# A change to a kernel

A Trainium2 kernel in raw Bass. Each change is traced through the code before it is run; then its result is given, and at the end why.

## The inputs

From the reference program:

~~~python
D_MODEL = 1024
BATCH = 1
SEQ = 512
DEPTH = 1
DEC_BATCH = 8
DEC_SEQ = 16
PAST_LEN = 1024
CHUNK = 64
GLA_BLOCK = 16
EPS = 1e-6
SSD_HEADS = 16
SSD_HEAD_DIM = 64
SSD_INNER = SSD_HEADS * SSD_HEAD_DIM
SSD_GROUPS = 2
SSD_STATE = 128
SSD_CONV = 4
SSD_CONV_DIM = SSD_INNER + 2 * SSD_GROUPS * SSD_STATE
GLA_HEADS = 4
GLA_DK = 128
GLA_DV = 256
GLA_RANK = 16
GLA_TAU = 16.0
ML_HEADS = 4
ML_DK = 256
ML_DV = 256
ML_INNER = ML_HEADS * ML_DV
FFN_HIDDEN = -(-8 * D_MODEL // (3 * 256)) * 256
IN_SPLITS = (SSD_INNER, SSD_CONV_DIM, SSD_HEADS,
             GLA_HEADS * GLA_DK, GLA_HEADS * GLA_DK, GLA_HEADS * GLA_DV,
             GLA_HEADS * GLA_DV, GLA_RANK,
             ML_HEADS * ML_DK, ML_HEADS * ML_DK, ML_INNER,
             ML_HEADS, ML_HEADS, ML_INNER,
             3 * D_MODEL)
IN_DIM = sum(IN_SPLITS)
kernel_name = 'gated_parallel_ssd_gla_mlstm_stream_step'
~~~

The reference program's inputs, by name, type and shape:

~~~text
x_prompt: float32 [1, 512, 1024]
x_sample: float32 [8, 16, 1024]
c_prompt: float32 [1, 1024]
c_sample: float32 [8, 1024]
state_ssd_conv: float32 [1, 8, 3, 1536]
state_ssd: float32 [1, 8, 16, 64, 128]
state_gla: float32 [1, 8, 4, 128, 256]
state_mlstm_c: float32 [1, 8, 4, 256, 256]
state_mlstm_n: float32 [1, 8, 4, 256]
state_mlstm_m: float32 [1, 8, 4]
w_ada: float32 [1, 1024, 6144]
b_ada: float32 [1, 6144]
g_pre_mix: float32 [1, 1024]
g_post_mix: float32 [1, 1024]
g_pre_ffn: float32 [1, 1024]
g_post_ffn: float32 [1, 1024]
w_in: float32 [1, 1024, 12840]
ssd_conv_w: float32 [1, 4, 1536]
ssd_conv_b: float32 [1, 1536]
ssd_dt_bias: float32 [1, 16]
ssd_a_log: float32 [1, 16]
ssd_d: float32 [1, 16]
ssd_norm: float32 [1, 1024]
gla_w_gate: float32 [1, 16, 512]
gla_b_gate: float32 [1, 512]
gla_norm: float32 [1, 1024]
ml_b_i: float32 [1, 4]
ml_b_f: float32 [1, 4]
ml_b_o: float32 [1, 1024]
ml_norm: float32 [1, 1024]
b_branch: float32 [1, 3072]
w_br_ssd: float32 [1, 1024, 1024]
w_br_gla: float32 [1, 1024, 1024]
w_br_ml: float32 [1, 1024, 1024]
w_out: float32 [1, 1024, 1024]
w_ffn_gate: float32 [1, 1024, 2816]
w_ffn_up: float32 [1, 1024, 2816]
w_ffn_down: float32 [1, 2816, 1024]
~~~

## The kernel

This version passes the check below. Parts that the changes do not touch are left out, as marked.

~~~python
from contextlib import ExitStack
import numpy as np
import concourse.bass as bass
from concourse import mybir
F32 = mybir.dt.float32
F32R = mybir.dt.float32r
BF16 = mybir.dt.bfloat16
ALU = mybir.AluOpType
ACT = mybir.ActivationFunctionType
AX = mybir.AxisListType.X
P = 128
D = 1024
KT = D // P
SEQ, DEC_B, DEC_S = 512, 8, 16
T = SEQ + DEC_B * DEC_S
NT = T // P
NPT = SEQ // P
# ... lines 18 to 22 left out
GLA_H, GLA_K, GLA_V, RANK = 4, 128, 256, 16
# ... lines 24 to 34 left out
SMALL = 40
# ... lines 36 to 54 left out
        same = seg[:, None] == seg[None, :]
# ... lines 56 to 74 left out
    def sb(self, name, shape, dt=F32):
        return self.stack.enter_context(self.nc.sbuf_tensor(self.tag + name, shape, dt))
# ... lines 77 to 102 left out
def rows_of(ap, n):
    return ap.partition_broadcast(n)
# ... lines 105 to 110 left out
        last = nc.tensor.matmul(acc[j * 32:(j + 1) * 32, :], c_t[:, k, :], w[:, j * CB:(j + 1) * CB],
                                start=(k == 0), stop=(k == KT - 1))
    return last
def add_row(nc, out, col, ident, stop):
    return nc.tensor.matmul(out, over(col, 1, P), ident, start=False, stop=stop, is_transpose=True)
# ... lines 116 to 124 left out
        if self.shared is None or name in self.single:
# ... lines 126 to 150 left out
    def __init__(self, kind, how, pieces, dst=0, units=None, mate=None):
        self.kind, self.how, self.pieces, self.dst, self.mate = kind, how, pieces, dst, mate
        self.n_units = units or (4 if kind == "CM" else NT)
class Projection:
    RING, WIDE_RING = 4, 3
    ALONE, BOTH = (0, 4), (1, 2, 3)
    TM = ("copy_tm", "silu_tm", "bias_tm")
# ... lines 158 to 162 left out
        E = m.sem
# ... lines 164 to 189 left out
    def tabulate(self):
        U, N = len(self.units), len(self.chunks)
        self.first, self.final = [None] * N, [None] * N
        self.ring, self.nth, self.bank, self.rank = [], [], [], []
# ... lines 194 to 212 left out
        self.blocks, self.free_at, held, at = {}, {}, [None] * 8, None
# ... lines 214 to 271 left out
        before = [k for k in range(n) if self.slot[k] == s]
# ... lines 273 to 281 left out
    def split_hi(self, act, n, q):
# ... lines 283 to 293 left out
        self.nc.scalar.activation(hi[:, k, 0:w], raw[:, k, 0:w], ACT.Copy).then_inc(self.hi_done, 1)
# ... lines 295 to 310 left out
    def block(self, part, n, q):
        own = self.blocks[n, q]
        flat = part[:].rearrange("p s k c -> p (s k c)")[:, own[0] * 512:(own[-1] + 1) * 512]
        return flat if self.chunks[n].how == "down" else flat.rearrange("p (k c) -> p k c", k=4)
    def block_hi(self, act, n, q):
# ... lines 316 to 320 left out
        self.nc.scalar.activation(self.block(self.hi, n, q), self.block_source(n, q), ACT.Copy).then_inc(self.hi_done, 1)
# ... lines 322 to 337 left out
    def multiply(self, pe, u, part=None):
# ... lines 339 to 400 left out
    def act_unit(self, act, u, part=None):
# ... lines 402 to 416 left out
        if c.how in self.CM:
# ... lines 418 to 420 left out
            if c.how == "copy_cm":
                nc.scalar.activation(out, acc[:, 0:HALF], ACT.Copy).then_inc(read, 1)
# ... lines 423 to 426 left out
        elif c.how in ("copy_tm", "silu_tm"):
# ... lines 428 to 431 left out
            if c.how == "copy_tm":
                nc.scalar.activation(out, acc, ACT.Copy).then_inc(read, 1)
            else:
                nc.scalar.activation(out, acc, ACT.Tanh, scale=0.5).then_inc(self.tanh_done, 1)
# ... lines 436 to 450 left out
    def act_late(self, act, u):
        how = self.how(u)
        if how == "bias_tm":
            out = self.tm_slot(u)
            self.evicted(act, u)
            self.nc.scalar.activation(out, out, ACT.Tanh, scale=0.5).then_inc(self.biased, 1)
# ... lines 457 to 479 left out
    def dve_unit(self, dve, u, part=None):
# ... lines 481 to 574 left out
class Head(Stage):
# ... lines 576 to 578 left out
        self.nc, self.m, self.mx, self.ident, self.proj, self.conv = nc, m, mx, consts("ident"), proj, conv
# ... lines 580 to 586 left out
        self.bias, self.rows = m.sb("bias", [P, CB]), m.sb("rows", [P, CB])
# ... lines 588 to 595 left out
    def sp_start(self, sp):
        E = self.m.sem
# ... lines 598 to 603 left out
        for h in range(2):
            for k in range(KT):
                sp.dma_start(self.half(self.w[:, k], h), self.half(self.w_k[:, k, 0:QW], h)).then_inc(self.w_in(h, k), 16)
                if h == 0 and k == 1:
                    for g in range(QUADS):
                        rows = self.b_ada[0, 0:QW].rearrange("(a h g c) -> a g h c", a=2, h=2, g=2)[g // 2, g % 2]
                        sp.dma_start(self.bias[g * 32:(g + 1) * 32, :].rearrange("p (h c) -> p h c", h=2),
                                     rows_of(rows, 32)).then_inc(E("b_in"), 16)
# ... lines 612 to 614 left out
    def act_start(self, act):
        E, nc = self.m.sem, self.nc
# ... lines 617 to 632 left out
        for h in range(2):
            act.wait_ge(E("cols"), h + 1)
            for part, k in self.ORDER[h]:
# ... lines 636 to 639 left out
                else:
                    at = (slice(None), k, slice(0, HALF) if part == 0 else slice(HALF, SEQ))
                    bias, scale = self.mods[:, 0, k, 0:1], self.mods[:, 1, k, 0:1]
# ... lines 643 to 651 left out
        E, nc, stat = self.m.sem, self.nc, self.stat
# ... lines 653 to 661 left out
        E, nc = self.m.sem, self.nc
# ... lines 663 to 677 left out
            nc.vector.tensor_tensor(self.rows[:, own], self.product_out(h), self.bias[:, own], ALU.add).then_inc(E("rows"), 1)
# ... lines 679 to 719 left out
        E, nc = self.m.sem, self.nc
# ... lines 721 to 762 left out
        pe.wait_ge(self.m.sem("rows"), h + 1)
# ... lines 764 to 773 left out
class Convolution(Stage):
# ... lines 775 to 779 left out
        self.nc, self.m, self.ident, self.mx = nc, m, consts("ident"), mx
# ... lines 781 to 783 left out
        self.rows, self.bias_rows = early_rows[0:NR, 0:XBC], early_rows[0:8 * KT, XBC:XBC + P]
# ... lines 785 to 787 left out
        self.sums = m.sb("sums", [P, 2, T])
# ... lines 789 to 791 left out
        self.flat = mx[:].rearrange("p b n -> p (b n)")
        E = m.sem
# ... lines 794 to 827 left out
    def take(self, act, c, half, acc, read):
        nc, s = self.nc, c % 2
        if half == 0:
            if c >= 2:
                act.wait_ge(self.summed, c - 1)
            nc.scalar.activation(self.raw_p[:, s, HIST:HIST + HALF], acc[:, 0:HALF], ACT.Copy).then_inc(read, 1)
# ... lines 834 to 836 left out
        nc.scalar.activation(self.raw_s[:, s, :, HIST:], acc[:, cut:HALF].rearrange("p (b t) -> p b t", b=DEC_B),
                             ACT.Copy).then_inc(read, 1)
# ... lines 839 to 844 left out
        raw_p, raw_s, sums, tail = self.raw_p, self.raw_s, self.sums, self.tail
# ... lines 846 to 877 left out
        at = self.bank(c) * 512
# ... lines 879 to 888 left out
        at = self.bank(c) * 512
# ... lines 890 to 911 left out
class Ssd(Stage):
    H, N, G, HG = SSD_H, SSD_N, 2, SSD_H // 2
    LAST = NT - 1
# ... lines 915 to 922 left out
        self.nc, self.m, self.consts, self.mx, self.row_scratch = nc, m, consts, mx, row_scratch
        self.x_tm, self.b_tm, self.bc_cm, self.small_tm = keep[0], keep[1], keep[2], small_tm
        self.pm, self.params, self.y_out, self.z_landed = pm, params, y_out, z_landed
        H, G, N = self.H, self.G, self.N
# ... lines 927 to 930 left out
        self.turned, self.row = m.sb("turned", [NT * H, P]), m.sb("row", [P, 2, self.HG, P])
# ... lines 932 to 942 left out
        rows = lambda ap: ap.rearrange("(c a) (g j h) q n -> a g c (h q) j n", a=2, g=G, h=2)
        self.state_rows, self.new_rows = rows(state_in), rows(state_sample)
        self.prompt_rows = state_prompt.rearrange("(j h) q n -> (h q) j n", h=2)
    def heads(self, ap):
        return ap.rearrange("p (h q) -> p h q", q=SSD_P)
# ... lines 948 to 953 left out
        E = self.m.sem
# ... lines 955 to 964 left out
        E = self.m.sem
        sp.wait_ge(E("y_ready"), i + 1)
        sp.dma_start(self.y_out[i * P:(i + 1) * P, :], self.y[:, i % 2]).then_inc(E("y_out%d" % (i % 2)), 16)
    def load_params(self, sp):
        for k, src in enumerate(self.params):
            sp.dma_start(self.par[:, k, :], rows_of(src, P)).then_inc(self.m.sem("par_in"), 16)
# ... lines 971 to 974 left out
    def sp(self, sp, step):
        E, kind = self.m.sem, step[0]
        if step == ("prep", 3):
            sp.wait_ge(E("tail"), 1)
            sp.dma_start(self.row_scratch, self.turned[:]).then_inc(E("par_in"), 16)
            sp.wait_ge(E("par_in"), 64)
# ... lines 981 to 1016 left out
    def act_exps(self, act, i, g, half):
        E, nc = self.m.sem, self.nc
# ... lines 1019 to 1027 left out
        part = self.w[:, g, 4 * half:4 * half + 4, :]
        nc.scalar.activation(part, part, ACT.Exp, scale=-1.0).then_inc(E("dexp"), 1)
    def act_squares(self, act, gi):
        E, i, g = self.m.sem, gi // 2, gi % 2
# ... lines 1032 to 1035 left out
    def act(self, act, step):
        E, nc, sm, kind = self.m.sem, self.nc, self.sm, step[0]
        if step == ("prep", 0):
            act.wait_ge(E("par_in"), 48)
# ... lines 1040 to 1044 left out
            nc.scalar.activation(self.par[:, 1, :], self.par[:, 1, :], ACT.Copy, scale=-1.0).then_inc(E("par"), 1)
# ... lines 1046 to 1048 left out
        elif step == ("prep", 2):
# ... lines 1050 to 1052 left out
            nc.scalar.activation(sm[:, self.EL], self.sums(1), ACT.Exp).then_inc(E("exps"), 1)
# ... lines 1054 to 1068 left out
        elif kind == "s0":
            it = step[1]
            for c, b in enumerate(self.STREAM_BANKS):
# ... lines 1072 to 1074 left out
                nc.scalar.activation(self.s_t[:, c, :], self.mx[:, b, :], ACT.Copy).then_inc(E("s_t"), 1)
# ... lines 1076 to 1083 left out
        E = self.m.sem
        dve.wait_ge(E("dexp"), 2 * (2 * i + g) + half + 1)
        part = self.w[:, g, 4 * half:4 * half + 4, :]
# ... lines 1087 to 1089 left out
        E, i, g = self.m.sem, gi // 2, gi % 2
# ... lines 1091 to 1094 left out
        E, i, g = self.m.sem, gi // 2, gi % 2
# ... lines 1096 to 1102 left out
    def dve_carried(self, dve, gi, bank):
        E, i, g = self.m.sem, gi // 2, gi % 2
        if i >= 2 and g == 0:
            dve.wait_ge(E("y_out%d" % (i % 2)), 16 * (i // 2))
        self.nc.vector.tensor_tensor(self.heads(self.half(self.y[:, i % 2], g)), self.heads(self.mx[:, bank, :]),
                                     self.per_head(i, self.EA, g), ALU.mult).then_inc(E("y0"), 1)
    def dve_state(self, dve, gi):
        E, i, g = self.m.sem, gi // 2, gi % 2
        st = self.half(self.state, g)
        self.nc.vector.tensor_tensor(self.heads(st), self.heads(st), self.per_head(i, self.EL, g), ALU.mult)
# ... lines 1113 to 1116 left out
        E = self.m.sem
# ... lines 1118 to 1122 left out
    def dve(self, dve, step):
        E, nc, sm, kind = self.m.sem, self.nc, self.sm, step[0]
        if step == ("prep", 0):
            nc.vector.memset(self.state[:], 0.0)
            dve.wait_ge(E("par_in"), 48)
            nc.vector.tensor_tensor(sm[:, self.V0], self.small_tm[:, :, RANK:RANK + self.H],
# ... lines 1129 to 1156 left out
        elif kind == "a":
# ... lines 1158 to 1161 left out
            self.nc.vector.tensor_tensor(self.heads(self.half(self.xdt, g)), self.heads(self.half(self.x_tm[:, i], g)),
                                         self.per_head(i, self.DT, g), ALU.mult)
            self.nc.vector.tensor_tensor(self.heads(self.half(self.xd, g)), self.heads(self.half(self.x_tm[:, i], g)),
                                         over(self.par[:, 2, g * self.HG:(g + 1) * self.HG], 2, SSD_P), ALU.mult)
            if g == 0:
                dve.wait_ge(E("scores"), i + 1)
                nc.vector.tensor_tensor(self.sc[:], self.mx[:, 0, 0:self.G * P].rearrange("p (g t) -> p g t", g=self.G),
                                        over(self.consts("tris" if i == self.LAST else "trip"), 1, self.G), ALU.mult)
# ... lines 1170 to 1173 left out
            nc.vector.tensor_tensor(self.heads(self.half(self.xt, g)), self.heads(self.half(self.xdt, g)),
# ... lines 1175 to 1216 left out
        E, nc, sq = self.m.sem, self.nc, self.sq[:, i % 2]
# ... lines 1218 to 1222 left out
        E, kind = self.m.sem, step[0]
# ... lines 1224 to 1228 left out
        E, i, g = self.m.sem, gi // 2, gi % 2
# ... lines 1230 to 1242 left out
    def pe(self, pe, step):
        E, nc, sm, kind = self.m.sem, self.nc, self.sm, step[0]
        H, cut, mx = self.H, NPT * self.H, self.mx
        flat = lambda ap: ap.rearrange("p t h -> p (t h)")
        if step == ("prep", 1):
            pe.wait_ge(E("da"), 1)
            nc.tensor.matmul(mx[:, 0, 0:cut], self.consts("trip"), flat(sm[:, self.DA, 0:NPT, :]), start=True, stop=True)
            nc.tensor.matmul(mx[:, 0, cut:NT * H], self.consts("tris"), sm[:, self.DA, self.LAST, :], start=True,
                             stop=True).then_inc(E("acum_ps"), 1)
        elif step == ("prep", 2):
            pe.wait_ge(E("acum"), 1)
            nc.tensor.transpose(mx[0:NT * H, 0, 384:512], flat(sm[:, self.AC]), self.consts("ident"))
            nc.tensor.matmul(mx[:, 0, NT * H:NT * H + cut], self.consts("lastp"), flat(sm[:, self.AC, 0:NPT, :]),
# ... lines 1256 to 1258 left out
        elif step == ("prep", 3):
            pe.wait_ge(E("dec_arg"), 1)
            pe.wait_ge(E("exps"), 1)
            nc.tensor.matmul(mx[:, 0, 256:256 + P], self.consts("ones"), flat(self.dec_arg[:]), start=True, stop=True
# ... lines 1263 to 1336 left out
class Gla(Stage):
    H, V, W, LAST = GLA_H, GLA_V, GLA_H * P, NT - 1
    NL = [len(LEVELS)] * NPT + [len([l for l in LEVELS if 2 * l <= DEC_S])]
    BEGIN = [i * (len(LEVELS) + 1) for i in range(NT)]
    SB, NI = 4, 2 * GLA_H
    STEPS = ([("gate", k) for k in range(3)] + [("ln", 0), ("la", 0), ("la", 1)]
             + [("tile", s) for s in range(BEGIN[NT - 1] + NL[NT - 1] + 4)]
             + [("mask", 0)] + [("stream", it) for it in range(NI)] + [("root", 0), ("norm", 0)])
    def __init__(self, nc, m, consts, mx, small_cm, pt, pm, w_gate, b_gate, state_in, state_prompt, state_sample, y_out,
                 landed, gr_landed):
        self.nc, self.m, self.consts, self.mx, self.small_cm = nc, m, consts, mx, small_cm
# ... lines 1348 to 1355 stand in the diff
        self.ex, self.xf = m.sb("ex", [P, 2, H, P]), m.sb("xf", [P, 2, H, P])
        self.att = m.sb("att", [P, 2, H, P])
        self.qg, self.kt, self.kt_tm = m.sb("qg", [P, H, P]), m.sb("kt", [P, H, P]), m.sb("kt_tm", [P, W])
        self.e_last = m.sb("e_last", [P, H, DEC_B])
        self.state = m.sb("state", [P, H, V])
        self.s_in = m.sb("s_in", [P, self.SB, 4, V])
        self.tmp_la = self.s_in[:].rearrange("p s c v -> p (s c v)")[:, 0:NT * W].rearrange("p (t w) -> p t w", t=NT)
        self.q_b, self.k_b = self.xf, self.ex[:].rearrange("p a h t -> p a (h t)")
# ... lines 1364 to 1366 left out
        rows = lambda ap: ap.rearrange("(c a) h k v -> a h k c v", a=2)
        self.state_rows, self.new_rows = rows(state_in), rows(state_sample)
        self.prompt_rows = state_prompt.rearrange("h k v -> k h v")
        self.fb = [sum(n + 2 for n in self.NL[:i]) for i in range(NT)]
        self.lb = [sum(self.NL[:i]) for i in range(NT)]
    def flat(self, ap):
        return ap.rearrange("p h t -> p (h t)")
    def halves(self, ap, l):
        return self.flat(ap).rearrange("p (n a l) -> p n a l", a=2, l=l)
# ... lines 1376 to 1378 left out
        at = lambda c, n=1: slice(32 * c, 32 * (c + n))
# ... lines 1380 to 1384 left out
    def heads(self, ap):
        return ap.rearrange("p (h t) -> p h t", h=self.H)
# ... lines 1387 to 1389 left out
        E = self.m.sem
# ... lines 1391 to 1395 left out
        E, s, tok = self.m.sem, i % 2, slice(i * P, (i + 1) * P)
# ... lines 1397 to 1401 left out
        E, s, tok = self.m.sem, i % 2, slice(i * P, (i + 1) * P)
# ... lines 1403 to 1409 left out
        sp.dma_start(self.s_in[:, s], self.state_rows[it % 2][it // 2]).then_inc(self.m.sem("s_in%d" % s), 16)
    def store_y(self, sp, i):
        E = self.m.sem
        sp.wait_ge(E("y_ready"), i + 1)
        sp.dma_start(self.y_out[i * P:(i + 1) * P, :], self.y[:]).then_inc(E("y_out"), 16)
# ... lines 1415 to 1425 stand in the diff
            self.load(sp, 1)
        elif kind == "tile":
            if step[1] == 0:
                sp.wait_ge(E("la"), NT)
                for it in range(self.SB):
# ... lines 1431 to 1447 left out
                self.load_state(sp, it + 3)
            sp.wait_ge(E("s_new"), it + 1)
            sp.dma_start(self.new_rows[it % 2][it // 2], self.s_in[:, it % self.SB]
                         ).then_inc(E("s_out%d" % (it % self.SB)), 16)
# ... lines 1452 to 1457 stand in the diff
        if i:
            act.wait_ge(E("root"), i)
# ... lines 1460 to 1472 stand in the diff
            self.act_gate(act, self.GATES[step[1] - 1])
        elif kind == "ln":
            self.act_gate(act, self.GATES[2])
            act.drain()
            for t in range(NT):
                nc.scalar.activation(self.tmp_la[:, t], self.tmp_la[:, t], ACT.Ln, bias=1.0).then_inc(E("ln"), 1)
# ... lines 1479 to 1501 stand in the diff
                if t == n + 4 and i < self.LAST:
                    self.act_squares(act, i)
        elif kind == "root":
            self.act_squares(act, self.LAST)
    def pool_root(self, pool, i):
        E, nc, sq = self.m.sem, self.nc, self.sq
# ... lines 1508 to 1511 left out
    def pool(self, pool, step):
        E, nc, kind, W = self.m.sem, self.nc, step[0], self.W
        if kind == "tile":
            for i, t in self.active(step):
                n = self.NL[i]
                if t <= n + 1:
                    j = self.fb[i] + t
                    bc, e = self.bc[:, i % 2], self.ex[:, j % 2]
                    if t == 0:
                        pool.wait_ge(E("bc"), i + 1)
                    if j >= 2:
                        pool.wait_ge(E("factored"), j - 1)
                    if t < n:
                        l = LEVELS[len(LEVELS) - n + t]
                        b, e = self.halves(bc, l), self.halves(e, l)
                        r = b[:, :, 0, l - 1:l].to_broadcast([P, W // (2 * l), l])
                        nc.gpsimd.tensor_tensor(e[:, :, 0, :], r, b[:, :, 0, :], ALU.subtract)
                        nc.gpsimd.tensor_tensor(e[:, :, 1, :], b[:, :, 1, :], r, ALU.subtract)
                    elif t == n:
                        nc.gpsimd.tensor_copy(e, bc)
                    else:
                        w = DEC_S if i == self.LAST else P
                        b = self.flat(bc).rearrange("p (n w) -> p n w", w=w)
                        end = b[:, :, w - 1:w].to_broadcast([P, W // w, w])
                        nc.gpsimd.tensor_tensor(self.flat(e).rearrange("p (n w) -> p n w", w=w), end, b, ALU.subtract)
# ... lines 1537 to 1541 left out
    def dve_factor(self, dve, i, j):
        E, nc, n = self.m.sem, self.nc, self.NL[i]
        f, idx = self.fb[i] + j, self.lb[i] + j
        ex, qk = self.ex[:, f % 2], self.qk[:, i % 2]
        dve.wait_ge(E("ex"), f + 1)
        if j < n:
# ... lines 1548 to 1550 left out
            x, e = self.halves(self.xf[:, idx % 2], l), self.halves(ex, l)
            for a, src in ((0, qk[:, 1]), (1, qk[:, 0])):
                nc.vector.tensor_tensor(x[:, :, a, :], e[:, :, a, :], self.halves(src, l)[:, :, a, :], ALU.mult)
        elif j == n:
            if i:
                dve.wait_ge(E("o_ps"), i)
            nc.vector.tensor_tensor(self.qg[:], ex, qk[:, 0], ALU.mult)
        else:
            if i:
                dve.wait_ge(E("kt_tr"), i)
            nc.vector.tensor_tensor(self.kt[:], ex, qk[:, 1], ALU.mult)
        dve.drain().then_inc(E("factored"), 1)
    def dve_mask(self, dve, i, j):
        E, nc, n = self.m.sem, self.nc, self.NL[i]
# ... lines 1565 to 1568 left out
        nc.vector.copy_predicated(att, over(self.consts("level%d" % l).bitcast(mybir.dt.uint32), 1, self.H),
                                  self.heads(self.mx[:, 2 + idx % 2, :])).then_inc(E("masked"), 1)
# ... lines 1571 to 1573 left out
        E = self.m.sem
# ... lines 1575 to 1582 left out
        dve.drain().then_inc(E("y_ready"), 1)
        dve.drain().then_inc(E("done"), 1)
    def dve(self, dve, step):
        E, nc, kind, H = self.m.sem, self.nc, step[0], self.H
        if kind == "gate":
# ... lines 1588 to 1598 stand in the diff
                nc.vector.scalar_tensor_tensor(self.la[:, t], self.la[:, t], 0.0, self.tmp_la[:, t], ALU.min,
                                               ALU.subtract).then_inc(E("la"), 1)
        elif kind == "tile":
# ... lines 1602 to 1607 stand in the diff
                    nc.vector.memset(self.att[:, i % 2], 0.0)
                    dve.drain()
                    nc.vector.copy_predicated(self.att[:, i % 2], over(self.consts("ident").bitcast(mybir.dt.uint32), 1, H),
                                              self.heads(self.mx[:, 0, :])).then_inc(E("diag_read"), 1)
                if 1 <= t <= n + 2:
# ... lines 1613 to 1615 left out
                if t == n + 4 and i < self.LAST:
                    dve.wait_ge(E("e_last"), i + 1)
                    dve.wait_ge(E("upd"), i + 1)
                    dve.wait_ge(E("o_ps"), i + 1)
                    for h in range(H):
                        last = nc.vector.scalar_tensor_tensor(self.state[:, h, :], self.state[:, h, :],
                                                              self.e_last[:, h, 0:1], self.upd(h), ALU.mult, ALU.add)
# ... lines 1623 to 1625 left out
        elif kind == "mask":
            dve.wait_ge(E("kt_tm"), NT)
            dve.wait_ge(E("e_last"), NT)
# ... lines 1629 to 1636 left out
        elif kind == "stream":
# ... lines 1638 to 1640 left out
            for c in range(4):
                last = nc.vector.scalar_tensor_tensor(s_in[:, c, :], s_in[:, c, :],
                                                      self.e_last[:, h, 2 * c + a:2 * c + a + 1],
                                                      self.mx[:, c, 0:self.V], ALU.mult, ALU.add)
            last.then_inc(E("s_new"), 1)
        elif kind == "norm":
            self.dve_y(dve, self.LAST)
    def pe(self, pe, step):
# ... lines 1649 to 1660 stand in the diff
        elif kind == "stream":
            it = step[1]
            h, a, s = it // 2, it % 2, it % self.SB
            if it:
                pe.wait_ge(E("s_new"), it)
# ... lines 1666 to 1679 left out
    def pe_tile(self, pe, i, t):
        E, nc, n, H = self.m.sem, self.nc, self.NL[i], self.H
        qk, v, ident = self.qk[:, i % 2], self.v[:, i % 2], self.consts("ident")
        if t == 0:
            pe.wait_ge(E("in%d" % (i % 2)), 32 * (i // 2 + 1))
            if i >= 2:
                pe.wait_ge(E("state"), i - 1)
            elif i == 0:
                pe.wait_ge(E("gate"), NT)
            for h in range(H):
                for rows, cols in self.blocks(1):
# ... lines 1691 to 1702 stand in the diff
            if idx >= 2:
                pe.wait_ge(E("masked"), idx - 1)
            x = self.xf[:, idx % 2]
            for h in range(H):
                for rows, cols in self.blocks(LEVELS[len(LEVELS) - n + t - 2]):
                    last = nc.tensor.matmul(self.heads(self.mx[:, 2 + idx % 2, :])[rows, h, cols], x[:, h, rows], x[:, h, cols],
                                            start=True, stop=True)
# ... lines 1710 to 1718 stand in the diff
            last.then_inc(E("kt_tr"), 1)
            pe.wait_ge(E("att"), i + 1)
            if i:
                pe.wait_ge(E("state"), i)
# ... lines 1723 to 1740 left out
class Mlstm(Stage):
    H, V, K, LAST = ML_H, ML_V, ML_K, NT - 1
    V1 = ML_V + 1
    K_SCALE = float(ML_K) ** -0.5
    G, F, MI, WI, EM, WT, DC, DEN, REC = range(9)
    NI = 2 * ML_H
    STREAM_BANKS = (1, 2, 4, 5)
    STEPS = ([("gate", 0), ("gate", 1)]
# ... lines 1749 to 1755 left out
        self.nc, self.m, self.consts, self.masks, self.mx, self.small_tm = nc, m, consts, masks, mx, small_tm
# ... lines 1757 to 1759 left out
        H, V, K, V1 = self.H, self.V, self.K, self.V1
# ... lines 1761 to 1780 left out
        rows = lambda ap: ap.rearrange("(c e) h (a p) k -> e h c p a k", e=2, p=P)
        self.c_rows, self.c_new_rows = rows(c_in), rows(out_sample[0])
    def over(self, eng):
        E = self.m.sem
# ... lines 1785 to 1790 left out
        E, s, tok = self.m.sem, i % 2, slice(i * P, (i + 1) * P)
# ... lines 1792 to 1795 left out
        E = self.m.sem
# ... lines 1797 to 1809 left out
        E = self.m.sem
        sp.wait_ge(E("y_ready"), i + 1)
        sp.dma_start(self.y_out[i * P:(i + 1) * P, :], self.y[:]).then_inc(E("y_out"), 16)
    def sp(self, sp, step):
        E, kind, H = self.m.sem, step[0], self.H
        if step == ("gate", 0):
            for k in range(2):
                sp.dma_start(self.gate_b[:, k * H:(k + 1) * H], rows_of(self.b[k], P)).then_inc(E("par_in"), 16)
# ... lines 1818 to 1837 left out
        elif step == ("turn", 2):
# ... lines 1839 to 1842 left out
            for h in range(H):
                sp.dma_start(self.out_prompt[1][h].rearrange("(a p) -> p a", p=P), self.ct[:, h, :, self.V],
                             allow_slow_non_contiguous=True).then_inc(E("p_out"), 16)
# ... lines 1846 to 1863 left out
    def act_squares(self, act, i):
        E = self.m.sem
# ... lines 1866 to 1868 left out
        for h in range(self.H):
            self.nc.scalar.activation(self.junk[:, h], self.y[:, h * self.V:(h + 1) * self.V], ACT.Square,
                                      scale=self.sm[:, i % 2, self.REC, h:h + 1], accum_out=self.sq[:, 0, h:h + 1])
        act.drain().then_inc(E("squared"), 1)
    def act(self, act, step):
        E, nc, kind, H = self.m.sem, self.nc, step[0], self.H
        if step == ("gate", 0):
            act.wait_ge(E("gates"), 1)
            nc.scalar.activation(self.gt2[:, 0], self.gt[:, :, H:2 * H], ACT.Abs)
            act.drain()
            nc.scalar.activation(self.gt2[:, 1], self.gt2[:, 0], ACT.Exp, scale=-1.0)
# ... lines 1880 to 1883 left out
        elif kind == "wts":
# ... lines 1885 to 1887 left out
            nc.scalar.activation(sm[:, self.WI, :], sm[:, self.WI, :], ACT.Exp)
            nc.scalar.activation(sm[:, self.EM, :], fm[:, 1, :], ACT.Exp, scale=-1.0)
# ... lines 1890 to 1892 left out
            for h in range(H):
                last = nc.scalar.activation(self.w[:, h, :], self.mx[:, 1, h * P:(h + 1) * P], ACT.Exp,
# ... lines 1895 to 1897 left out
            nc.scalar.activation(sm[:, self.WT:self.DC + 1, :], sm[:, self.WT:self.DC + 1, :], ACT.Exp
                                 ).then_inc(E("end"), 1)
            for b in range(2):
# ... lines 1901 to 1903 left out
                nc.scalar.activation(self.k_tm[:, 2 * b:2 * b + 2, :], self.mx[:, 3 + b, :].rearrange(
                    "p (h k) -> p h k", h=2), ACT.Copy, scale=self.K_SCALE).then_inc(E("k_tm"), 1)
        elif kind == "head" and step[2] < H:
# ... lines 1907 to 1910 left out
            nc.scalar.activation(self.num[:, h, :], self.mx[:, 3, 0:self.V1], ACT.Copy).then_inc(E("num"), 1)
        elif step == ("turn", 0):
            act.wait_ge(E("n_tr"), 1)
            nc.scalar.activation(self.n_t[:].rearrange("p a b -> p (a b)"), self.mx[:, 0, 256:256 + 2 * H * DEC_B],
                                 ACT.Copy).then_inc(E("n_t"), 1)
        elif step == ("turn", 1):
            for h in range(H):
                act.wait_ge(E("p_tr"), h + 1)
                nc.scalar.activation(self.c_out[:, h], self.mx[:, self.STREAM_BANKS[h], :].rearrange("p (a k) -> p a k", a=2),
                                     ACT.Copy
                                     ).then_inc(E("p_c"), 1)
        elif kind == "s0":
            it = step[1]
            h, e = it // 2, it % 2
            for c, b in enumerate(self.STREAM_BANKS):
# ... lines 1926 to 1928 left out
                nc.scalar.activation(self.ct_b[:, c, :, 0:self.V],
                                     self.mx[:, b, :].rearrange("p (a v) -> p a v", a=2), ACT.Copy).then_inc(E("ct_b"), 1)
            for a in range(2):
                nc.scalar.activation(self.ct_b[:, :, a, self.V],
                                     self.n_t[:, 2 * h + a, :].rearrange("p (c e) -> p c e", e=2)[:, :, e], ACT.Copy
# ... lines 1934 to 1937 left out
        E, nc, sq = self.m.sem, self.nc, self.sq
# ... lines 1939 to 1951 left out
        E, nc, sm = self.m.sem, self.nc, self.sm[:, i % 2]
# ... lines 1953 to 1967 left out
        E = self.m.sem
# ... lines 1969 to 1977 left out
    def dve(self, dve, step):
        E, nc, kind, H = self.m.sem, self.nc, step[0], self.H
        if step == ("gate", 0):
# ... lines 1981 to 1986 left out
            dve.wait_ge(E("par_in"), 32)
            nc.vector.tensor_tensor(self.gt[:], self.small_tm[:, :, RANK + SSD_H:SMALL], over(self.gate_b[:], 1, NT),
# ... lines 1989 to 2099 left out
        E, nc, kind, H, mx = self.m.sem, self.nc, step[0], self.H, self.mx
# ... lines 2101 to 2103 left out
            nc.tensor.matmul(mx[:, 0, 64:64 + NPT * H], self.consts("trip"), self.gt[:, 0:NPT, H:2 * H], start=True,
                             stop=True)
            nc.tensor.matmul(mx[:, 0, 64 + NPT * H:64 + NT * H], self.consts("tris"), self.gt[:, self.LAST, H:2 * H],
                             start=True, stop=True).then_inc(E("f_ps"), 1)
# ... lines 2108 to 2242 left out
        self.mx, self.ident, self.mod_cols, self.g_cols = mx, consts("ident"), mod_cols, g_cols
# ... lines 2244 to 2247 left out
        self.rows = m.sb("rows", [P, self.NG, CB])
# ... lines 2249 to 2283 left out
        at = D + part * D + k * P
# ... lines 2285 to 2326 left out
        self.nc, self.m, self.mx, self.ident = nc, m, mx, consts("ident")
        self.small_cm, self.small_tm, self.last_unit, self.proj = small_cm, small_tm, last_unit, proj
# ... lines 2329 to 2346 left out
class Merge(Stage):
    NB, RING = 3, 4
    STEPS = [("rows", i, t) for i in range(3) for t in range(NT)]
    def __init__(self, nc, m, consts, mx, ys, gt, norm_cols, acts, proj, first):
        self.nc, self.m, self.mx, self.ident = nc, m, mx, consts("ident")
# ... lines 2352 to 2358 left out
        self.gate = m.sb("gate", [P, self.RING, HALF])
# ... lines 2360 to 2365 left out
        E = self.m.sem
# ... lines 2367 to 2371 left out
        E = self.m.sem
# ... lines 2373 to 2377 left out
        row = (k // 2) * P
# ... lines 2379 to 2388 left out
        E = self.m.sem
# ... lines 2390 to 2403 left out
    def act(self, act, step):
        E = self.m.sem
# ... lines 2406 to 2409 left out
        for k in range(KT):
            last = self.nc.scalar.activation(self.yt[i][0][:, k, t * P:(t + 1) * P],
                                             self.mx[:, 2 * (n % 2) + k // 4, (k % 4) * P:(k % 4 + 1) * P], ACT.Copy,
                                             scale=self.norm_cols[:, i * KT + k:i * KT + k + 1])
        last.then_inc(E("yt_hi"), 1)
    def dve(self, dve, step):
        E = self.m.sem
# ... lines 2417 to 2432 left out
    def add(self, dve, nth, acc, read):
        E, nc = self.m.sem, self.nc
        i, c = nth // 16, nth % 16
        at = (slice(None), c // 2, slice((c % 2) * HALF, (c % 2 + 1) * HALF))
        dve.wait_ge(E("gate_in%d" % (nth % self.RING)), 16 * (nth // self.RING + 1))
        gate = self.gate[:, nth % self.RING]
        if i == 0:
            nc.vector.scalar_tensor_tensor(self.merged[at], gate, 1.0, acc, ALU.add, ALU.mult).then_inc(read, 1)
# ... lines 2441 to 2443 left out
        nc.vector.scalar_tensor_tensor(tmp, gate, 1.0, acc, ALU.add, ALU.mult).then_inc(read, 1)
# ... lines 2445 to 2448 left out
        at = (slice(None), c // 2, slice((c % 2) * HALF, (c % 2 + 1) * HALF))
        return self.acts[0][at], self.acts[1][at], self.merged[at]
    def split_hi(self, act, nth):
# ... lines 2452 to 2455 left out
        self.nc.scalar.activation(hi, src, ACT.Copy).then_inc(E("m_hi"), 1)
# ... lines 2457 to 2461 left out
class Norm(Stage):
# ... lines 2463 to 2481 left out
    def load_gates(self, sp):
        landed = self.proj.mo_bias_in
        sp.dma_start(self.g_rows[:], rows_of(self.g_post, P)).then_inc(landed, 16)
# ... lines 2485 to 2502 left out
    def x1_stored(self, eng, tiles):
        for s in range(2):
            if tiles > s:
                eng.wait_ge(self.m.sem("x1_out%d" % s), 16 * ((tiles - s + 1) // 2))
    def take(self, act, t, c, acc, read):
# ... lines 2508 to 2510 left out
        self.nc.scalar.activation(self.mix[:, t % 2, c:c + CW], acc, ACT.Copy).then_inc(read, 1)
    def act(self, act, step):
# ... lines 2513 to 2521 left out
        elif kind == "turn":
            for q in range(2):
                act.wait_ge(E("moved"), 2 * t + q + 1)
                nc.scalar.activation(self.acts[0][:, 4 * q:4 * q + 4, t * P:(t + 1) * P],
                                     self.part(t, q), ACT.Copy).then_inc(E("hi"), 1)
# ... lines 2527 to 2593 left out
class Ffn(Stage):
# ... lines 2595 to 2597 left out
    P1, U, V, W, G0, G1, F0, F1 = range(8)
# ... lines 2599 to 2633 left out
    def gate(self, act, k, acc, read):
# ... lines 2635 to 2652 left out
    def split_hi(self, act, k, n, x):
# ... lines 2654 to 2660 left out
        self.nc.scalar.activation(self.place(0, n, x), self.product(k, n, x), ACT.Copy).then_inc(E("f_hi"), 1)
# ... lines 2662 to 2717 left out
    def dve_quarter(self, dve, u, n, x, acc, read):
# ... lines 2719 to 2731 left out
        elif x == 5:
            dve.wait_ge(proj.acc_full, u + 1)
            add(self.G1, bank(5), self.W).then_inc(free(5), 1)
# ... lines 2735 to 2791 left out
    def sp_start(self, sp):
        E = self.m.sem
        sp.wait_ge(self.proj.lo_done, self.proj.index[self.spare, 1] + 1)
        sp.dma_start(self.gp[:], rows_of(self.g_post, P)).then_inc(E("gate_in"), 16)
# ... lines 2796 to 2806 left out
    def act_turned(self, act, k):
# ... lines 2808 to 2812 left out
        self.nc.scalar.activation(self.t_hi[:, k], self.t_part(k), ACT.Copy).then_inc(E("t_hi"), 1)
# ... lines 2814 to 2902 left out
def layer(nc, products, consts, masks, act_hi, act_lo, proj, a, outs, c_t, mod, scratch, shared, x_rows, y_rows):
    pt, pm, gt, ys, rows = scratch
    small_cm, small_tm, br_bias, norm_cols, g_cols, mod_cols, pre_cols, mods, table, x, xt, early_rows = shared
# ... lines 2906 to 3027 left out
    with nc.Block() as block:
# ... lines 3029 to 3078 left out
        def _(sp):
            head.sp_start(sp)
            for stage, x in plan:
# ... lines 3082 to 3086 left out
                elif stage != "rest":
# ... lines 3088 to 3096 left out
                    if stage is gla and x == "early":
                        sp.dma_start(proj.mo_bias[:], rows_of(a["ml_b_o"][0], P)).then_inc(proj.mo_bias_in, 16)
            sp.wait_ge(ffn.m.sem("stored"), 32 * NT)
    sems.done = opening.handles + early.handles[last.n:]
def projection_chunks(a):
# ... lines 3102 to 3120 left out
    tiles = lambda c: range(c.n_units) if c.how not in Projection.TM else \
# ... lines 3122 to 3147 left out
def build(nc, a, outs):
    with ExitStack() as stack:
# ... lines 3150 to 3157 left out
        def consts(name):
            at, w = CONST_AT[name]
            return table[:, at:at + w]
# ... lines 3161 to 3179 left out
        small_cm, small_tm = m.sb("small_cm", [SMALL, T]), m.sb("small_tm", [P, NT, SMALL])
# ... lines 3181 to 3194 left out
def kernel(**inputs):
# ... lines 3196 to 3203 left out
    args["table"] = nc.dram_tensor("in_table", (P, CONST_ALL + (len(MASKS) - 1) * P), F32, kind="ExternalInput").ap()
# ... lines 3205 to 3208 left out
~~~

## The check

Each version is built for the chip and then run in the instruction-level simulator with its race detector on. The run must end, and the outputs must be finite and agree with the reference within bounds. A version can fail by a data race, a semaphore race, a deadlock, NaN or inf, wrong values, a read of memory that it has not written, or a refusal by the build. The simulator fills memory that was never written with NaN and refuses most reads of bytes that still belong to an earlier tile.

## Change 1, to the kernel above

~~~diff
--- before.py
+++ after.py
@@ -1348,8 +1348,8 @@
         self.pm, self.w_gate, self.b_gate, self.y_out, self.landed = pm, w_gate, b_gate, y_out, landed
         self.gr_landed = gr_landed
         H, V, W = self.H, self.V, self.W
-        self.gb, self.gw = m.sb("gb", [P, W]), m.sb("gw", [P, W])
-        self.glr = m.sb("glr", [P, P])
+        self.gb, self.gw = m.sb("gb", [P, H]), m.sb("gw", [P, W])
+        self.glr, self.keep = m.sb("glr", [P, T]), m.sb("keep", [P, W])
         self.qk, self.v, self.gr = m.sb("qk", [P, 2, 2, H, P]), m.sb("v", [P, 2, D]), m.sb("gr", [P, 2, D])
         self.la = m.sb("la", [P, NT, W])
         self.bc = m.sb("bc", [P, 2, H, P])
@@ -1415,11 +1415,12 @@
     def sp(self, sp, step):
         E, kind = self.m.sem, step[0]
         if step == ("gate", 0):
-            sp.dma_start(self.gb[:], rows_of(self.b_gate, P)).then_inc(E("par_in"), 16)
+            sp.dma_start(self.gb[:], self.b_gate.rearrange("(h p) -> p h", p=P), allow_slow_non_contiguous=True
+                         ).then_inc(E("par_in"), 16)
             for g in range(4):
                 rows = slice(32 * g, 32 * g + RANK)
                 sp.dma_start(self.gw[rows, :], self.w_gate).then_inc(E("par_in"), 16)
-                sp.dma_start(self.glr[rows, :], self.small_cm[0:RANK, g * P:(g + 1) * P]).then_inc(E("par_in"), 16)
+                sp.dma_start(self.glr[rows, :], self.small_cm[0:RANK, :]).then_inc(E("par_in"), 16)
             self.landed(sp)
             self.load(sp, 0)
         elif step == ("gate", 1):
@@ -1452,6 +1453,8 @@
         elif kind == "norm":
             self.store_y(sp, self.LAST)
     GATES = [(0, 1), (2, 3), (4,)]
+    def piece(self, ap, g):
+        return ap[:, 0:NPT, g * P:(g + 1) * P] if g < self.H else ap[:, self.LAST, :]
     def act_squares(self, act, i):
         E = self.m.sem
         act.wait_ge(E("o_ps"), i + 1)
@@ -1460,13 +1463,14 @@
         for h in range(self.H):
             self.nc.scalar.activation(self.junk[:, h], self.out(h), ACT.Square, accum_out=self.sq[:, 0, h:h + 1])
         act.drain().then_inc(E("squared"), 1)
-    def act_gate(self, act, tiles):
+    def act_gate(self, act, pieces):
         E, nc = self.m.sem, self.nc
-        for t in tiles:
+        for t in pieces:
             act.wait_ge(E("gate"), t + 1)
-            nc.scalar.activation(self.tmp_la[:, t], self.la[:, t], ACT.Abs)
+            part = self.piece(self.tmp_la, t)
+            nc.scalar.activation(part, self.piece(self.la, t), ACT.Abs)
             act.drain()
-            nc.scalar.activation(self.tmp_la[:, t], self.tmp_la[:, t], ACT.Exp, scale=-1.0)
+            nc.scalar.activation(part, part, ACT.Exp, scale=-1.0)
     def act(self, act, step):
         E, nc, kind = self.m.sem, self.nc, step[0]
         if kind == "gate" and step[1]:
@@ -1479,23 +1483,18 @@
         elif kind == "tile":
             for i, t in self.active(step):
                 n, f = self.NL[i], self.fb[i]
-                if t == 0:
-                    act.wait_ge(E("bc_ps"), i + 1)
-                    if i >= 2:
-                        act.wait_ge(E("factored"), self.fb[i - 1])
-                    nc.scalar.activation(self.flat(self.bc[:, i % 2]), self.mx[:, 1, :], ACT.Copy, scale=1.0 / 16
-                                         ).then_inc(E("bc"), 1)
                 if 1 <= t <= n + 2:
                     j = f + t - 1
                     act.wait_ge(E("arg"), j + 1)
-                    nc.scalar.activation(self.ex[:, j % 2], self.ex[:, j % 2], ACT.Exp).then_inc(E("ex"), 1)
+                    nc.scalar.activation(self.ex[:, j % 2], self.ex[:, j % 2], ACT.Exp, scale=1.0 / 16
+                                         ).then_inc(E("ex"), 1)
                 if t == n + 2:
                     w = DEC_S if i == self.LAST else P
                     if i:
                         act.wait_ge(E("state"), i)
                     nc.scalar.activation(self.e_last[:, :, 0:P // w],
                                          self.bc[:, i % 2].rearrange("p h (n w) -> p h n w", w=w)[:, :, :, w - 1],
-                                         ACT.Exp).then_inc(E("e_last"), 1)
+                                         ACT.Exp, scale=1.0 / 16).then_inc(E("e_last"), 1)
                 if t == n + 3:
                     act.wait_ge(E("kt_tr"), i + 1)
                     nc.scalar.activation(self.kt_tm[:], self.mx[:, 1, :], ACT.Copy).then_inc(E("kt_tm"), 1)
@@ -1588,11 +1587,21 @@
             if step[1] == 0:
                 nc.vector.memset(self.state[:], 0.0)
                 nc.vector.memset(self.power[:], -0.5)
+                nc.vector.memset(self.keep[:], 1.0)
                 dve.drain().then_inc(E("init"), 1)
+                nc.vector.memset(self.keep[:].rearrange("p (n w) -> p n w", w=P)[:, :, 0], 0.0)
                 dve.wait_ge(E("par_in"), 16 * 9)
-            for t in self.GATES[step[1]]:
-                dve.wait_ge(E("gate_ps"), t + 1)
-                nc.vector.tensor_tensor(self.la[:, t], self.mx[:, t, :], self.gb[:], ALU.add).then_inc(E("gate"), 1)
+            for g in self.GATES[step[1]]:
+                dve.wait_ge(E("gate_ps"), g + 1)
+                out = self.piece(self.la, g)
+                if g < H:
+                    nc.vector.tensor_scalar(out, self.heads(self.mx[:, g, :]), self.gb[:, g:g + 1], None, ALU.add
+                                            ).then_inc(E("gate"), 1)
+                    continue
+                for h in range(H):
+                    last = nc.vector.tensor_scalar(out[:, h * P:(h + 1) * P], self.mx[:, g, h * P:(h + 1) * P],
+                                                   self.gb[:, h:h + 1], None, ALU.add)
+                last.then_inc(E("gate"), 1)
         elif kind == "la":
             for t in ((0, 1), (2, 3, 4))[step[1]]:
                 dve.wait_ge(E("ln"), t + 1)
@@ -1602,6 +1611,13 @@
             for i, t in self.active(step):
                 n = self.NL[i]
                 if t == 0:
+                    if i == self.LAST:
+                        nc.vector.memset(self.keep[:].rearrange("p (n w) -> p n w", w=DEC_S)[:, :, 0], 0.0)
+                    if i >= 2:
+                        dve.wait_ge(E("e_last"), i - 1)
+                    dve.drain()
+                    nc.vector.tensor_tensor_scan(self.flat(self.bc[:, i % 2]), self.keep[:], self.la[:, i, :], 0.0,
+                                                 ALU.mult, ALU.add).then_inc(E("bc"), 1)
                     dve.wait_ge(E("diag"), i + 1)
                     if i >= 2:
                         dve.wait_ge(E("o_ps"), i - 1)
@@ -1649,12 +1665,15 @@
         E, nc, kind, H, V = self.m.sem, self.nc, step[0], self.H, self.V
         if step == ("gate", 0):
             pe.wait_ge(E("par_in"), 16 * 9)
-            for g in range(4):
+            for g in range(H):
                 rows = slice(32 * g, 32 * g + RANK)
-                nc.tensor.matmul(self.mx[:, g, :], self.glr[rows, :], self.gw[rows, :], start=True, stop=True
-                                 ).then_inc(E("gate_ps"), 1)
-            nc.tensor.matmul(self.mx[:, 4, :], self.small_cm[0:RANK, 4 * P:5 * P], self.gw[0:RANK, :], start=True,
-                             stop=True).then_inc(E("gate_ps"), 1)
+                nc.tensor.matmul(self.mx[:, g, :], self.gw[rows, g * P:(g + 1) * P], self.glr[rows, 0:SEQ], start=True,
+                                 stop=True).then_inc(E("gate_ps"), 1)
+            for g in range(H):
+                rows = slice(32 * g, 32 * g + RANK)
+                last = nc.tensor.matmul(self.mx[:, 4, g * P:(g + 1) * P], self.gw[rows, g * P:(g + 1) * P],
+                                        self.glr[rows, SEQ:T], start=True, stop=True)
+            last.then_inc(E("gate_ps"), 1)
         elif kind == "tile":
             for i, t in self.active(step):
                 self.pe_tile(pe, i, t)
@@ -1691,12 +1710,6 @@
                     last = nc.tensor.matmul(self.heads(self.mx[:, 0, :])[rows, h, cols], qk[:, 1, h, rows], qk[:, 0, h, cols],
                                             start=True, stop=True)
             last.then_inc(E("diag"), 1)
-            pe.wait_ge(E("la"), i + 1)
-            tri = self.consts("tris" if i == self.LAST else "trip")
-            for h in range(H):
-                last = nc.tensor.matmul(self.mx[:, 1, h * P:(h + 1) * P], self.la[:, i, h * P:(h + 1) * P], tri,
-                                        start=True, stop=True)
-            last.then_inc(E("bc_ps"), 1)
         if 2 <= t <= n + 1:
             idx = self.lb[i] + t - 2
             pe.wait_ge(E("factored"), self.fb[i] + t - 1)
@@ -1710,9 +1723,7 @@
             last.then_inc(E("level"), 1)
         if t == n + 3:
             pe.wait_ge(E("factored"), self.fb[i] + n + 2)
-            if i < self.LAST:
-                pe.wait_ge(E("bc"), i + 2)
-            else:
+            if i:
                 pe.wait_ge(E("state"), i)
             for h in range(H):
                 last = nc.tensor.transpose(self.mx[:, 1, h * P:(h + 1) * P], self.kt[:, h, :], ident)
~~~

### Trace

1. Hunks in order.
- `gb` becomes [P, H], `glr` becomes [P, T], and `keep` [P, W] is new.
- SP loads `gb` channel-major and gives each row group all T tokens of `small_cm`. `par_in` still receives 1 + 8 increments of 16.
- `piece(ap, g)` is new. `act_gate` works on pieces.
- ACT loses the bank 1 to `bc` copy. `ex` and `e_last` take scale 1/16.
- DVE builds `keep` and adds the bias per head. At tile t == 0 it runs `tensor_tensor_scan` into `bc` and increments `bc`.
- PE gate products swap operands, and bank 4 takes four products. The triangular matmul on bank 1 and `bc_ps` go. The wait before the `kt` transposes changes from `bc` to `state`.

2. Gate products. For g = 2, rows are 64..79, the stationary operand is `gw[64:80, 256:384]` and the moving one is `glr[64:80, 0:512]`. The output is [128 channels, 512 tokens] in bank 2, exactly 2 KiB. Bank 4 receives [128,128] at columns 0, 128, 256 and 384 from `glr[rows, 512:640]`. Every group is start and stop at once, so clearing the written bits of bank 4 loses no partial sum: clearing leaves data alone.

3. Can the four bank 4 products collide? They use row groups 0, 32, 64 and 96 and write all four quadrants of one bank. The Trainium skill's PSUM page says that writes from different row tiles into one bank and quadrant at the same time raise a collision, and its TensorE page that matmuls on distinct row groups run concurrently. The old code put groups 0..3 in banks 0..3. Only the last product carries a semaphore and nothing stands between the four. On silicon this is a real exposure. PE issue and completion stay in program order, destinations are disjoint, and the DVE reader waits for `gate_ps` 5. Whether the simulator's detector treats overlapping row tiles of one engine as a conflict is not shown by any printed line. It stays open as the main risk.

4. Operands of the gate. DVE and PE both wait for `par_in` at 16 * 9 = 144, the full count of nine DMAs. `b_gate` "(h p) -> p h" gives [128, 4], matching `gb`. `w_gate` columns are h * 128 + p, so `gb[:, g:g+1]` is the bias of head g. The destination `glr[rows, :]` is [16, 640] and the source is [16, 640]. SP now also reads columns 512..639 of `small_cm`. The line that makes SP wait for the small projection is left out. The old PE product already consumed those columns in this same step, but that orders PE only, so the SP side cannot be closed from print.

5. Bias add. For g = 1, `piece(self.la, 1)` is `la[:, 0:4, 128:256]`, shape [P, 4, 128]. `self.heads(self.mx[:, 1, :])` is [P, 4, 128], because H and NPT are both 4: its first axis is the token tile. The shapes and meanings agree. For g = 4, `la[:, 4, :]` is filled by four head blocks of 128, and the increment sits on the last of them. One PSUM input and a [P,1] fp32 scalar are legal on VectorE. DVE handles (0,1), (2,3), (4), making `gate` 1..5.

6. Do the ACT pieces cross the per-tile `Ln`? `act_gate` waits for `gate` t + 1 and drains between Abs and Exp. All five pieces are finished by the drain ahead of the `Ln` loop, which then goes by tile t = 0..4. DVE waits for `ln` t + 1 before rewriting `la[:, t]`. Every Abs read precedes that drain, so the mixed indexing leaves no unordered read.

7. The scan. For tile 0, `keep` is 1 except 0 at columns 0, 128, 256 and 384, so state = keep * state + la restarts for each head. Column h * 128 + k of `bc` is the prefix sum of channel p of head h. That equals what `la.T @ trip` produced, without the 1/16. For tile 4 zeros go to every 16th column, 32 of them, matching the segmented `tris` over 128 decode tokens. Inputs are [P, 512] each and both start at partition 0, so no quadrant clash exists. Mult then add agrees with the intended recurrence.

8. Same-engine hazards around it. `keep` is set to 1, drained, partly zeroed, and read only after the `dve.drain()` at t == 0. That drain also covers the `la` results of step ("la", 1). Could the memset for tile 4 overtake the scan of tile 3? Tile 3 starts eight steps before tile 4 and passes `dve_factor`, each call ending in `dve.drain()`. The order is held.

9. Reuse of `bc[:, i % 2]`. At i = 2, DVE waits for `e_last` 1. ACT issues that after waiting for `arg` fb[0] + n + 1 = 9, Pool's last read of `bc` slot 0 (t = 8, the end subtraction). The `e_last` increment comes from the ACT instruction that is itself the last reader. i = 4 waits for 3, covering tile 2 in the same way. Tiles 0 and 1 find fresh slots. Pool's wait on `bc` i + 1 matches one increment per scan.

10. Scale. Pool only copies or subtracts `bc`, both linear, and ACT exponentiates with scale 1/16. `e_last` reads `bc` directly and is scaled too. Each printed use receives exactly one factor.

11. Bank 1 without `bc`. The `kt` transpose of tile i overwrites bank 1, which ACT read for `kt_tm` of tile i - 1. The new wait `state` >= i means the state update of tile i - 1 is complete. DVE issues it after `upd` i, the product that consumes `kt_tm`. PE's wait for `kt_tm` is among left-out lines, yet the data dependence needs it. For i = 0, the wait for `gate` NT covers the gate read of bank 1. The removed `la` wait guarded only the removed operand.

12. Deadlock. With seven levels BEGIN is 0, 8, 16, 24, 32. State of tile i - 1 is DVE step 8i + 3, and PE asks for it at 8i + 10 (step 39 for the last tile, against 35). The scan at 8i needs `e_last` of tile i - 2, ACT step 8i - 7. At step 8 DVE serves tile 0's t = 8, whose `arg` came from Pool one step earlier, before Pool waits for tile 1's `bc`. No cycle forms.

13. Bank 0 at i = 1: PE's diagonal products come after its waits for tile 0's `factored`, and DVE signals those after its tile 0 `diag_read` copy, with drains. The removed waits were not needed there.

14. Space: `gb` falls by 2032 bytes, `glr` rises by 2048 and `keep` adds 2048, for 2064 bytes per partition. The total cannot be formed.

15. Weighing: layout, scan resets, scaling, slot reuse and waits agree. The riskiest new access by dependency is the scan's overwrite of `bc`, closed by `dve.wait_ge(E("e_last"), i - 1)`. What remains is the four row groups sharing bank 4, which would be met first if the detector models it, and the hidden SP wait for `small_cm`. The expectation is a pass, with a bank conflict as the chief alternative.

Verdict before the run: it passes the check (chance of passing: 77 in 100).

### Result

The version failed with a data race.

~~~text
PsumBankConflict: PSUM bank conflict (core 0): PE WRITE(mx) and the earlier PE WRITE(mx) both use PSUM bank 6, partitions 0-31, and nothing orders them: the earlier instruction is PE instruction #2645 and engine PE is only synchronized with PE instructions through #2592. PSUM collision: two Tensor Engine matmuls from different row tiles (stationary operands at SBUF partitions 0 and 32, tiling mode 32x128) write the same PSUM bank quadrant (partitions 0-127 and 0-127) without ordering. The PE array runs different row tiles of one tiling mode concurrently; on trn2 this is NRT error 1004 (PSUM_COLLISION) at 4 or more fp32 columns per matmul and silently wrong sums at 1-2 columns.
Prior Instruction I-10594 :  PE Matmult out=[dt.float32@mx_set+2048:[[3072, 128], [1, 128]]] in=[dt.float32@gl_glr_set+512:[[640, 16], [1, 128]], dt.float32@gl_gw_set:[[512, 16], [1, 128]]] start_tensor_calc=True stop_tensor_calc=True tile_size=(32, 128) tile_position=(0, 0) 
Current Instruction I-10595 :  PE Matmult out=[dt.float32@mx_set+2176:[[3072, 128], [1, 128]]] in=[dt.float32@gl_glr_set+20992:[[640, 16], [1, 128]], dt.float32@gl_gw_set+16512:[[512, 16], [1, 128]]] start_tensor_calc=True stop_tensor_calc=True tile_size=(32, 128) tile_position=(32, 0) 
~~~

## Trying a fix

Step 3 found this. The second product of the tail loop, I-10595 on row tile 32, writes `mx` bank 4 (PSUM bank 6) unordered after I-10594 on row tile 0. All four tail products must use one row tile; rows 0..15 already hold the full operands.

~~~diff
--- before.py
+++ after.py
@@ -1671,7 +1671,6 @@
                                  stop=True).then_inc(E("gate_ps"), 1)
             for g in range(H):
-                rows = slice(32 * g, 32 * g + RANK)
-                last = nc.tensor.matmul(self.mx[:, 4, g * P:(g + 1) * P], self.gw[rows, g * P:(g + 1) * P],
-                                        self.glr[rows, SEQ:T], start=True, stop=True)
+                last = nc.tensor.matmul(self.mx[:, 4, g * P:(g + 1) * P], self.gw[0:RANK, g * P:(g + 1) * P],
+                                        self.glr[0:RANK, SEQ:T], start=True, stop=True)
             last.then_inc(E("gate_ps"), 1)
         elif kind == "tile":
~~~

All bank 4 products now start at SBUF partition 0, so queue order suffices, and the other row tiles write only banks 1 to 3. Values, counts and space stay as they were. The build and the loads before this product already ran. What remains is code the first stop hid: the scan, its reuse of `bc`, and the changed bank 1 wait, whose left-out neighbours are likely sound. A pass is expected. Chance of passing: 86 in 100.

The patched version passed the check.

The run confirms that one row tile for all four tail products cures the reported conflict in the simulator; the patched version was not run on a chip. The values stay, and only the chance for these four to overlap is given up. "must use one row tile" is too strong: waits between the products would also order them. "likely sound" in the forecast guessed at left-out lines. The printed code shows no other place to mend.

## Why change 1 failed

The deciding rule is in the Trainium skill's PSUM page: different row tiles may not access one bank and quadrant at the same time, and software must order them. Disjoint columns do not help. Before the change, the four row tiles wrote four different banks, and bank 4 had a single product. A chip would be harmed too: the page measured error 1004 at 4 or more fp32 columns.

The trace in hindsight. Step 3 found the exact place and the rule, then left it open: "Whether the simulator's detector treats overlapping row tiles of one engine as a conflict is not shown by any printed line." Its comfort, "PE issue and completion stay in program order, destinations are disjoint", does not answer the hazard. The PSUM page's collision is by bank and quadrant, and it was measured between TensorE writes of different row tiles. Step 15 then forecast a pass against a known chip error.

The printed code pointed the same way: the old loop over row groups wrote `self.mx[:, g, :]`, and the lone bank 4 product used `self.gw[0:RANK, :]`.

Step 4's open question about SP reading `small_cm` columns 512 to 639 did not decide the case: the patched version passed with that load unchanged. Step 2's remark on written bits holds but does not bear on the fault. Step 9 has a slip that changes nothing: with `fb[0]` = 0 and n = 7, the ACT wait for `arg` is fb[0] + n + 2 = 9, not fb[0] + n + 1.

To carry over. When a change splits one matmul into several of one tiling mode that share a PSUM bank and a 32-partition quadrant of it, compare the start partitions of their stationary operands: if these fall in different 32-row groups and no semaphore wait or drain stands between the products, they can collide even at disjoint columns.
